# A change to a kernel

A Trainium2 kernel in Tile. Each change is traced through the code before it is run; then its result is given, and at the end why.

## The inputs

From the reference program:

~~~python
D_MODEL = 1024
BATCH = 1
SEQ = 2048
DEPTH = 1
N_MIXERS = 2
N_HEADS = 16
HEAD_DIM = D_MODEL // N_HEADS
KV_LATENT = D_MODEL // 4
IDX_HEADS = 8
IDX_DIM = 64
TOPK_MAX = 256
Q_BLOCK = 128
POOL_WINDOWS = (2, 4, 8, 16)
POOL_GROUPS = len(POOL_WINDOWS)
POOL_GROUP_DIM = D_MODEL // POOL_GROUPS
D_FF = -(-(8 * D_MODEL) // (3 * 256)) * 256
Q_COLS = N_HEADS * HEAD_DIM
QIDX_COLS = IDX_HEADS * IDX_DIM
A_IN_DIM = Q_COLS + KV_LATENT + QIDX_COLS + IDX_DIM + IDX_HEADS
N_A_LAYERS = (DEPTH + N_MIXERS - 1) // N_MIXERS
N_B_LAYERS = DEPTH // N_MIXERS
DEEPNORM_ALPHA = (2 * DEPTH) ** 0.25
DEEPNORM_BETA = (8 * DEPTH) ** -0.25
LN_EPS = 1e-5
RMS_EPS = 1e-6
kernel_name = 'hybrid_dsa_pool_deepnorm'
_drawn_inputs = setup_inputs
def setup_inputs(seed: int = 0) -> dict:
    key = jax.random.key(seed)
    ks = jax.random.split(key, 17)
    nrm = jax.random.normal
    f32 = jnp.float32
    d = D_MODEL
    return {
        'x': nrm(ks[0], (BATCH, SEQ, d), f32),
        'a_w_in': nrm(ks[1], (N_A_LAYERS, d, A_IN_DIM), f32) * d ** -0.5,
        'a_w_uk': nrm(ks[2], (N_A_LAYERS, N_HEADS, KV_LATENT, HEAD_DIM), f32) * KV_LATENT ** -0.5,
        'a_w_uv': nrm(ks[3], (N_A_LAYERS, N_HEADS, KV_LATENT, HEAD_DIM), f32) * KV_LATENT ** -0.5,
        'a_kv_norm_g': 1.0 + 0.02 * nrm(ks[4], (N_A_LAYERS, KV_LATENT), f32),
        'a_w_o': nrm(ks[5], (N_A_LAYERS, Q_COLS, d), f32) * (Q_COLS ** -0.5) * DEEPNORM_BETA,
        'b_w_in': nrm(ks[6], (N_B_LAYERS, d, d), f32) * d ** -0.5,
        'b_w_grp': nrm(ks[7], (N_B_LAYERS, POOL_GROUPS, POOL_GROUP_DIM, POOL_GROUP_DIM), f32) * POOL_GROUP_DIM ** -0.5,
        'b_scale': 1.0 + 0.1 * nrm(ks[8], (N_B_LAYERS, d), f32),
        'b_w_o': nrm(ks[9], (N_B_LAYERS, d, d), f32) * (d ** -0.5) * DEEPNORM_BETA,
        'f_w_gu': nrm(ks[10], (DEPTH, d, 2 * D_FF), f32) * d ** -0.5,
        'f_w_down': nrm(ks[11], (DEPTH, D_FF, d), f32) * (D_FF ** -0.5) * DEEPNORM_BETA,
        'ln_mix_g': 1.0 + 0.02 * nrm(ks[12], (DEPTH, d), f32),
        'ln_mix_b': 0.02 * nrm(ks[13], (DEPTH, d), f32),
        'ln_ffn_g': 1.0 + 0.02 * nrm(ks[14], (DEPTH, d), f32),
        'ln_ffn_b': 0.02 * nrm(ks[15], (DEPTH, d), f32),
    }
def setup_inputs(seed=0):
    import zlib
    import numpy as np
    out = dict(_drawn_inputs(seed))
    spreads = {}
    factors = {'a_kv_norm_g': 8.0,
     'ln_mix_g': 2.771,
     'ln_ffn_g': 8.252,
     'ln_ffn_b': 8.229,
     'ln_mix_b': 6.164}
    for name, (base, spread) in spreads.items():
        noise = np.random.default_rng([zlib.crc32(name.encode()), seed]).standard_normal(out[name].shape)
        drawn = base * np.exp(spread * noise) if base else spread * noise
        out[name] = jnp.asarray(drawn.astype(out[name].dtype))
    for name, factor in factors.items():
        out[name] = (out[name] * factor).astype(out[name].dtype)
    return out
~~~

## The kernel

This version passes the check below. Parts that the changes do not touch are left out, as marked.

~~~python
import math
from contextlib import ExitStack
import numpy as np
import concourse.bass as bass
import concourse.tile as tile
from concourse import mybir
from concourse.masks import make_identity
F32 = mybir.dt.float32
F32R = mybir.dt.float32r
F16 = mybir.dt.float16
BF16 = mybir.dt.bfloat16
I32 = mybir.dt.int32
U16 = mybir.dt.uint16
AF = mybir.ActivationFunctionType
ALU = mybir.AluOpType
AX = mybir.AxisListType
PSUM = bass.MemoryType.PSUM
DRAM = bass.MemoryType.DRAM
P = 128
D = 1024
T = 2048
KT = D // P
H = 16
HD = 64
NPAIR = H // 2
C = 256
IH = 8
TOPK = 256
DFF = 2816
NFF = DFF // P
NB = T // P
QUART = 512
NQUART = T // QUART
BPQ = QUART // P
ALPHA = 2.0 ** 0.25
NEG = -1.0e30
OFF_Q, OFF_C, OFF_QI, OFF_KI, OFF_WI = 0, 1024, 1280, 1792, 1856
WCOLS = 1056
XB = 8
ORDER = [("w", 0), ("i", 0), ("h", 0), ("i", 1), ("i", 2), ("i", 3), ("h", 3), ("h", 2), ("h", 1)]
BITS = {0: [(2, 3)], 1: [(4, 5), (6, 7)], 2: [(8, 9), (10, 11)], 3: [(12, 13), (14, 15)]}
SIGNS = {0: [], 1: [], 2: [], 3: []}
def chunks(n):
    assert n <= 1024 and n != 640
    return [(0, n)] if n <= 512 else [(0, 512), (512, n - 512)]
def wide(n):
    if n == 640:
        c = 384
    elif n <= 1024:
        return [(0, n)]
    else:
        c = {1152: 768, 1280: 768, 1408: 896, 1536: 768, 1664: 768, 1792: 896}.get(n, 1024)
    return [(0, c), (c, n - c)]
def trunk(tc, x, w_in, w_uk, w_uv, kv_g, w_o, w_gu, w_down, lm_g, lm_b, lf_g, lf_b, out, stop=99):
    nc = tc.nc
    store = nc.scalar
    es = ExitStack()
    cst = es.enter_context(tc.tile_pool(name="cst", bufs=1))
    dram = es.enter_context(tc.tile_pool(name="dram", bufs=1, space=DRAM))
    class Banks:
        def __init__(self, name, **tags):
            self.tags = tags
            self.name = name
        def __enter__(self):
            self.cm = tc.tile_pool(name=self.name, bufs=1, space=PSUM, reuse_waits="tile")
            self.pool = self.cm.__enter__()
            return self
        def __exit__(self, *a):
            return self.cm.__exit__(*a)
        def __call__(self, tag):
            n, w = self.tags[tag]
            return self.pool.tile([P, 512 * w], F32, name=tag, tag=tag, bufs=n)
    ident = cst.tile([P, P], F32, name="ident")
    make_identity(nc, ident)
    phalf = cst.tile([P, 1], F32, name="phalf")
    nc.vector.memset(phalf, -0.5)
    one = cst.tile([P, 1], F32, name="one")
    nc.vector.memset(one, 1.0)
    qis = dram.tile([2, IH * HD, T], F32, name="qis")
    qs = dram.tile([NPAIR, 2, P, T], F32, name="qs")
    ks = dram.tile([NPAIR, 2, P, T], F32, name="ks")
    vs = dram.tile([T, D], F32, name="vs")
    os_ = dram.tile([NPAIR, 2, P, T], F32, name="os_")
    hs = dram.tile([T, D], F32, name="hs")
    wkv = dram.tile([4, 2, P, D], F32, name="wkv")
    xs = dram.tile([NQUART, KT, 2, P, QUART], F32, name="xs")
    def f(ap):
        return ap.bitcast(F32)
    def split_lo(lo, src, hi, eng=None):
        (eng or nc.vector).tensor_tensor(out=lo, in0=src, in1=f(hi), op=ALU.subtract)
    def rsqrt_small(pool, var, eps, scale, tag):
        v, y, t, z = (pool.tile([P, 1], F32, name=tag + c, tag=tag + c, bufs=3) for c in "vytz")
        nc.vector.tensor_scalar(out=v, in0=var, scalar1=scale, scalar2=eps, op0=ALU.mult, op1=ALU.add)
        nc.gpsimd.tensor_tensor(out=y, in0=v, in1=phalf, op=ALU.pow)
        nc.vector.tensor_tensor(out=t, in0=y, in1=y, op=ALU.mult)
        nc.vector.tensor_tensor(out=t, in0=t, in1=v, op=ALU.mult)
        nc.vector.tensor_scalar(out=t, in0=t, scalar1=-0.5, scalar2=1.5, op0=ALU.mult, op1=ALU.add)
        nc.vector.tensor_tensor(out=z, in0=t, in1=y, op=ALU.mult)
        return z
    def wview(t, dims):
        n = int(np.prod(dims))
        pat = {2: "p (a b) -> p a b", 3: "p (a b c) -> p a b c"}[len(dims)]
        return t[:, :n].rearrange(pat, **dict(zip("abc", dims)))
    def load_split(pool, tag, dims, loads, nraw=2, nsp=2, cols=WCOLS):
        raw = pool.tile([P, cols], F32, name=tag + "raw", tag=tag + "raw", bufs=nraw)
        hi = pool.tile([P, cols], F32R, name=tag + "hi", tag=tag + "hi", bufs=nsp)
        lo = pool.tile([P, cols], F32R, name=tag + "lo", tag=tag + "lo", bufs=nsp)
        n = int(np.prod(dims))
        for fn, src in loads:
            nc.sync.dma_start(out=fn(wview(raw, dims)), in_=src)
        nc.gpsimd.tensor_scalar(out=hi[:, :n], in0=raw[:, :n], scalar1=1.0, scalar2=1.0, op0=ALU.mult, op1=ALU.mult)
        split_lo(lo[:, :n], raw[:, :n], hi[:, :n], nc.gpsimd)
        return wview(hi, dims), wview(lo, dims)
    def transposed(pool, bk, tag, src, t0, bufs, natbufs=2, spill=None):
        his, los = [], []
        for kt in range(KT):
            xn = pool.tile([P, BPQ, P], F32, name=tag + "n", tag=tag + "n", bufs=natbufs)
            nc.sync.dma_start(out=xn, in_=src[t0:t0 + QUART, kt * P:(kt + 1) * P].rearrange("(a p) c -> p a c", p=P))
            tp = bk("tp")
            for a in range(BPQ):
                nc.tensor.transpose(tp[:, a * P:(a + 1) * P], xn[:, a, :], ident)
            hi = pool.tile([P, QUART], F32R, name=tag + "h", tag=tag + "h", bufs=bufs)
            lo = pool.tile([P, QUART], F32R, name=tag + "l", tag=tag + "l", bufs=bufs)
            nc.scalar.copy(hi, tp)
            split_lo(lo, tp, hi)
            if spill is not None:
                store.dma_start(out=spill[kt, 0], in_=f(hi))
                store.dma_start(out=spill[kt, 1], in_=f(lo))
            his.append(hi)
            los.append(lo)
        return his, los
    def reloaded(pool, tag, src, bufs):
        his, los = [], []
        for kt in range(KT):
            hi = pool.tile([P, QUART], F32R, name=tag + "h", tag=tag + "h", bufs=bufs)
            lo = pool.tile([P, QUART], F32R, name=tag + "l", tag=tag + "l", bufs=bufs)
            nc.sync.dma_start(out=f(hi), in_=src[kt, 0])
            nc.sync.dma_start(out=f(lo), in_=src[kt, 1])
            his.append(hi)
            los.append(lo)
        return his, los
    def mm3(o, terms):
        n = len(terms)
        for i, (lh, ll, rh, rl) in enumerate(terms):
            nc.tensor.matmul(o, lhsT=lh, rhs=rh, start=(i == 0), stop=False)
            nc.tensor.matmul(o, lhsT=lh, rhs=rl, start=False, stop=False)
            nc.tensor.matmul(o, lhsT=ll, rhs=rh, start=False, stop=(i == n - 1))
    w3 = w_in.rearrange("(kt p) c -> p kt c", p=P)
    def kv_weights(pp):
        for i, w in enumerate((w_uk, w_uv)):
            u3 = w.rearrange("h (kt p) d -> p kt h d", p=P)
            for g in range(2):
                wh, wl = load_split(pp, "w", (2, 8, HD), [(lambda v, k=k: v[:, k], u3[:, k, 8 * g:8 * g + 8, :]) for k in range(2)])
                store.dma_start(out=wkv[2 * i + g, 0], in_=f(wh).rearrange("p a b c -> p (a b c)"))
                store.dma_start(out=wkv[2 * i + g, 1], in_=f(wl).rearrange("p a b c -> p (a b c)"))
    def kv_load(pp, i):
        hi = pp.tile([P, WCOLS], F32R, name="whi", tag="whi", bufs=2)
        lo = pp.tile([P, WCOLS], F32R, name="wlo", tag="wlo", bufs=2)
        nc.sync.dma_start(out=f(hi)[:, :D], in_=wkv[i, 0])
        nc.sync.dma_start(out=f(lo)[:, :D], in_=wkv[i, 1])
        return wview(hi, (2, 8, HD)), wview(lo, (2, 8, HD))
    def evac(pp, o, scale, dst, tok):
        hi = pp.tile([P, QUART], F32R, name="evh", tag="evh", bufs=2)
        lo = pp.tile([P, QUART], F32R, name="evl", tag="evl", bufs=2)
        if scale == 1.0:
            nc.scalar.copy(hi, o)
            split_lo(lo, o, hi)
        else:
            nc.scalar.activation(hi, o, AF.Copy, scale=scale)
            nc.vector.scalar_tensor_tensor(lo, o, scale, f(hi), op0=ALU.mult, op1=ALU.subtract)
        store.dma_start(out=dst[0, :, tok], in_=f(hi))
        store.dma_start(out=dst[1, :, tok], in_=f(lo))
    def proj_tile(pp, bk, xx, loads):
        xh, xl = xx
        wh, wl = load_split(pp, "w", (KT, P), loads)
        o = bk("mm")
        mm3(o, [(wh[:, k, :], wl[:, k, :], xh[k], xl[k]) for k in range(KT)])
        return o
    def index_part(pp, bk, st, t):
        t0 = t * QUART
        tok = slice(t0, t0 + QUART)
        xx = transposed(pp, bk, "x", x, t0, XB, spill=xs[t] if t in (1, 2) else None)
        xh, xl = xx
        kst = st["kst"]
        kc = w3[:, :, OFF_KI:OFF_KI + HD]
        o = proj_tile(pp, bk, xx, [(lambda v: v[:, :, 0:HD], kc), (lambda v: v[:, :, HD:P], kc)])
        kh = pp.tile([P, QUART], F32R, name="kh", tag="evh", bufs=2)
        nc.scalar.copy(kh, o)
        nc.vector.tensor_copy(kst[0:HD, tok], f(kh)[0:HD])
        split_lo(kst[HD:P, tok], o[HD:P], kh[HD:P])
        for j in range(IH // 2):
            c0 = OFF_QI + j * P
            o = proj_tile(pp, bk, xx, [(lambda v: v, w3[:, :, c0:c0 + P])])
            evac(pp, o, 0.125, qis[:, j * P:(j + 1) * P], tok)
        halves = [load_split(pp, "w", (4, C + IH), [
            (lambda v: v[:, :, 0:C], w3[:, hf * 4:hf * 4 + 4, OFF_C:OFF_C + C]),
            (lambda v: v[:, :, C:C + IH], w3[:, hf * 4:hf * 4 + 4, OFF_WI:OFF_WI + IH])]) for hf in range(2)]
        cth = pp.tile([P, 2, QUART], F32R, name="cth")
        ctl = pp.tile([P, 2, QUART], F32R, name="ctl")
        st["ct"] = cth, ctl
        for a in range(BPQ):
            sl = slice(a * P, (a + 1) * P)
            cb = bk("mm")
            mm3(cb[:, :C + IH], [(xh[k][:, sl], xl[k][:, sl], halves[k // 4][0][:, k % 4, :], halves[k // 4][1][:, k % 4, :]) for k in range(KT)])
            wi = st["wi"][t * BPQ + a]
            nc.vector.tensor_scalar(out=wi, in0=cb[:, C:C + IH], scalar1=float(np.float32(IH ** -0.5)), scalar2=None, op0=ALU.mult)
            sq = pp.tile([P, C], F32, name="sq", tag="cn", bufs=2)
            ss = pp.tile([P, 1], F32, name="ss", tag="ss", bufs=4)
            nc.scalar.activation(sq, cb[:, :C], AF.Square, accum_out=ss)
            rs = rsqrt_small(pp, ss, 1e-6, 1.0 / C, "rms")
            cn = pp.tile([P, C], F32, name="cn", tag="cn", bufs=2)
            nc.vector.scalar_tensor_tensor(cn, cb[:, :C], rs, st["gb"], op0=ALU.mult, op1=ALU.mult)
            tp = bk("tp")
            for k in range(2):
                nc.tensor.transpose(tp[:, k * P:(k + 1) * P], cn[:, k * P:(k + 1) * P], ident)
            tv = tp[:, :2 * P].rearrange("p (k q) -> p k q", k=2)
            nc.scalar.copy(cth[:, :, sl], tv)
            split_lo(ctl[:, :, sl], tv, cth[:, :, sl])
        return xx
    def scores(pp, bk, st, b):
        q0 = b * P
        wi = st["wi"][b]
        for h in range(IH):
            if h % 4 == 0:
                qd = pp.tile([P, 2, 4, P], F32R, name="qd", tag="qd", bufs=2)
                for e in range(2):
                    for c in range(2):
                        nc.sync.dma_start(out=f(qd)[e * HD:(e + 1) * HD, c],
                                          in_=qis[c, h * HD:(h + 4) * HD, q0:q0 + P].rearrange("(h d) t -> d h t", d=HD))
            for (w0, wn) in wide((b + 1) * P):
                o = bk("sc")
                for (s0, n) in chunks(wn):
                    for c in range(2):
                        nc.tensor.matmul(o[:, s0:s0 + n], lhsT=qd[:, c, h % 4, :], rhs=st["kst"][:, w0 + s0:w0 + s0 + n], start=(c == 0), stop=(c == 1))
                rl = pp.tile([P, 1024], F32, name="rl", tag="rl", bufs=2)
                nc.scalar.activation(rl[:, :wn], o[:, :wn], AF.Relu)
                sv = S[b][:, w0:w0 + wn]
                if h == 0:
                    nc.vector.tensor_scalar(out=sv, in0=rl[:, :wn], scalar1=wi[:, 0:1], scalar2=None, op0=ALU.mult)
                else:
                    nc.vector.scalar_tensor_tensor(sv, rl[:, :wn], wi[:, h:h + 1], sv, op0=ALU.mult, op1=ALU.add)
        dg = S[b][:, q0:q0 + P]
        nc.gpsimd.affine_select(out=dg, in_=dg, pattern=[[-1, P]], compare_op=ALU.is_ge, fill=NEG, base=0, channel_multiplier=1)
    def heads_part(pp, bk, st, t, xx):
        t0 = t * QUART
        tok = slice(t0, t0 + QUART)
        if xx is None:
            xx = reloaded(pp, "x", xs[t], XB)
        for j in range(NPAIR):
            o = proj_tile(pp, bk, xx, [(lambda v: v, w3[:, :, j * P:(j + 1) * P])])
            evac(pp, o, 0.125, qs[j], tok)
    def kv_part(pp, bk, st, t):
        t0 = t * QUART
        tok = slice(t0, t0 + QUART)
        cth, ctl = st["ct"]
        for g in range(2):
            wh, wl = kv_load(pp, g)
            for jj in range(4):
                o = bk("mm")
                w2 = slice(2 * jj, 2 * jj + 2)
                mm3(o, [(wh[:, k, w2, :], wl[:, k, w2, :], cth[:, k, :], ctl[:, k, :]) for k in range(2)])
                evac(pp, o, 1.0, ks[4 * g + jj], tok)
        for g in range(2):
            wh, wl = kv_load(pp, 2 + g)
            for a in range(BPQ):
                sl = slice(a * P, (a + 1) * P)
                o = bk("mm")
                mm3(o, [(cth[:, k, sl], ctl[:, k, sl], wh[:, k, :, :], wl[:, k, :, :]) for k in range(2)])
                ve = pp.tile([P, 512], F32, name="ve", tag="evl", bufs=2)
                nc.scalar.copy(ve, o)
                store.dma_start(out=vs[t0 + a * P:t0 + (a + 1) * P, g * 512:(g + 1) * 512], in_=ve)
    def small(tk, tag, dt=F32, m=1, bufs=2):
        return tk.tile([P, m], dt, name=tag, tag=tag, bufs=bufs)
    def col(t, i):
        return t[:, i:i + 1]
    def topk_bits(tk, grp):
        n = len(grp)
        u = []
        for b in grp:
            L = (b + 1) * P
            v = tk.tile([P, T], BF16, name="v16", tag="v16", bufs=4)
            nc.scalar.copy(v[:, :L], S[b].bitcast(BF16).rearrange("p (l two) -> p l two", two=2)[:, :, 1])
            u.append(v)
        cnt = small(tk, "cnt", m=n)
        ft = tk.tile([P, T], F32, name="ft", tag="ft", bufs=1)
        def count(data, thr):
            for i, b in enumerate(grp):
                L = (b + 1) * P
                nc.vector.tensor_scalar(out=ft.bitcast(data[i].dtype)[:, :L], in0=data[i][:, :L], scalar1=col(thr, i), scalar2=None,
                                        op0=ALU.is_ge, op1=ALU.add, accum_out=col(cnt, i))
        cand, gb_, fc, base, top, ex, scl, inv = (small(tk, k, I32, n) for k in ("cand", "gbit", "fc", "base", "top", "ex", "scl", "inv"))
        zero, exf, cf, gf, thr = (small(tk, k, F32, n) for k in ("zero", "exf", "cf", "gf", "thr"))
        nc.vector.memset(zero, 0.0)
        count(u, zero)
        nc.vector.tensor_scalar(out=gb_, in0=cnt, scalar1=float(TOPK), scalar2=-1.0, op0=ALU.is_lt, op1=ALU.mult)
        nc.vector.tensor_scalar(out=cand, in0=gb_, scalar1=-65536, scalar2=1 << 30, op0=ALU.bitwise_and, op1=ALU.bitwise_xor)
        for bit in range(30, 15, -1):
            count(u, cand.bitcast(F32))
            nc.vector.tensor_scalar(out=gb_, in0=cnt, scalar1=float(TOPK), scalar2=float(1 << bit), op0=ALU.is_lt, op1=ALU.mult)
            nxt = (1 << (bit - 1)) if bit > 16 else 0
            nc.vector.scalar_tensor_tensor(cand, gb_, nxt, cand, op0=ALU.bitwise_xor, op1=ALU.bitwise_xor)
        nc.vector.tensor_scalar(out=fc, in0=cand, scalar1=31, scalar2=65535, op0=ALU.arith_shift_right, op1=ALU.bitwise_and)
        nc.vector.tensor_tensor(out=base, in0=cand, in1=fc, op=ALU.bitwise_or)
        nc.vector.tensor_scalar(out=top, in0=base, scalar1=65535, scalar2=None, op0=ALU.bitwise_xor)
        nc.vector.tensor_scalar(out=ex, in0=cand, scalar1=0x7f800000, scalar2=None, op0=ALU.bitwise_and)
        nc.vector.tensor_scalar(out=exf, in0=ex, scalar1=-1.0, scalar2=float(277 << 23), op0=ALU.mult, op1=ALU.add)
        nc.vector.tensor_scalar(out=scl, in0=exf, scalar1=float(253 << 23), scalar2=None, op0=ALU.min)
        nc.vector.tensor_scalar(out=inv, in0=scl, scalar1=-1.0, scalar2=float(254 << 23), op0=ALU.mult, op1=ALU.add)
        basef, sclf, invf, topf = (t.bitcast(F32) for t in (base, scl, inv, top))
        lo = []
        for i, b in enumerate(grp):
            L = (b + 1) * P
            nc.vector.tensor_scalar(out=ft[:, :L], in0=S[b], scalar1=col(basef, i), scalar2=col(topf, i), op0=ALU.max, op1=ALU.min)
            v = tk.tile([P, T], U16, name="u16", tag="v16", bufs=4)
            nc.vector.tensor_scalar(out=v[:, :L], in0=ft[:, :L], scalar1=col(basef, i), scalar2=col(sclf, i), op0=ALU.subtract, op1=ALU.mult)
            lo.append(v)
        nc.vector.memset(cf, 32768.0)
        for bit in range(15, -1, -1):
            count(lo, cf)
            nc.vector.tensor_scalar(out=gf, in0=cnt, scalar1=float(TOPK), scalar2=-float(1 << bit), op0=ALU.is_lt, op1=ALU.mult)
            nxt = float(1 << (bit - 1)) if bit > 0 else 0.0
            nc.vector.scalar_tensor_tensor(cf, gf, nxt, cf, op0=ALU.add, op1=ALU.add)
        nc.vector.tensor_tensor(out=thr, in0=cf, in1=invf, op=ALU.mult)
        nc.vector.tensor_tensor(out=thr, in0=thr, in1=basef, op=ALU.add)
        for i, b in enumerate(grp):
            select(tk, b, col(thr, i), ft)
    def topk_signs(tk, b):
        L = (b + 1) * P
        ps_ = tk.tile([P, T], BF16, name="sj", tag="v16", bufs=4)
        sm, g = small(tk, "ssum", bufs=4), small(tk, "sg", I32, bufs=4)
        nf = small(tk, "nf", I32, bufs=4)
        def signs(bias):
            nc.scalar.activation(ps_[:, :L], S[b], AF.Sign, bias=bias, accum_out=sm)
        lim = float(2 * TOPK - 1 - L)
        signs(0.0)
        nc.vector.tensor_scalar(out=g, in0=sm, scalar1=lim, scalar2=-1.0, op0=ALU.is_lt, op1=ALU.mult)
        nc.vector.tensor_scalar(out=nf, in0=g, scalar1=-(1 << 30), scalar2=None, op0=ALU.bitwise_xor)
        for bit in range(30, -1, -1):
            signs(nf.bitcast(F32))
            nc.vector.tensor_scalar(out=g, in0=sm, scalar1=lim, scalar2=float(1 << bit), op0=ALU.is_lt, op1=ALU.mult)
            nxt = (1 << (bit - 1)) if bit > 0 else 0
            nc.vector.scalar_tensor_tensor(nf, g, nxt, nf, op0=ALU.bitwise_xor, op1=ALU.bitwise_xor)
        ft = tk.tile([P, T], F32, name="ft", tag="ft", bufs=1)
        fb, sgn, lo, hi, lo2, thr = (small(tk, "t" + k, I32) for k in ("fb", "sgn", "lo", "hi", "lo2", "thr"))
        cnt, dg, lo1, c1, nc_ = (small(tk, "t" + k) for k in ("cnt", "dg", "lo1", "c1", "nc"))
        nc.vector.tensor_scalar(out=fb, in0=nf, scalar1=-(1 << 31), scalar2=None, op0=ALU.bitwise_xor)
        nc.vector.tensor_scalar(out=ft[:, :L], in0=S[b], scalar1=fb.bitcast(F32), scalar2=None, op0=ALU.is_gt, op1=ALU.add, accum_out=cnt)
        nc.vector.tensor_scalar(out=sgn, in0=fb, scalar1=31, scalar2=None, op0=ALU.arith_shift_right)
        nc.vector.tensor_scalar(out=dg, in0=sgn, scalar1=2.0, scalar2=1.0, op0=ALU.mult, op1=ALU.add)
        nc.vector.scalar_tensor_tensor(dg, cnt, float(TOPK), dg, op0=ALU.is_ge, op1=ALU.mult)
        nc.vector.tensor_scalar(out=lo, in0=fb, scalar1=65535, scalar2=None, op0=ALU.bitwise_and)
        nc.vector.tensor_scalar(out=hi, in0=fb, scalar1=-65536, scalar2=None, op0=ALU.bitwise_and)
        nc.vector.tensor_tensor(out=lo1, in0=lo, in1=dg, op=ALU.add)
        nc.vector.tensor_scalar(out=c1, in0=lo1, scalar1=65536.0, scalar2=None, op0=ALU.is_ge)
        nc.vector.scalar_tensor_tensor(nc_, lo1, 0.0, c1, op0=ALU.is_lt, op1=ALU.subtract)
        nc.vector.scalar_tensor_tensor(hi, nc_, -65536.0, hi, op0=ALU.mult, op1=ALU.add)
        nc.vector.tensor_copy(lo2, lo1)
        nc.vector.tensor_scalar(out=lo2, in0=lo2, scalar1=65535, scalar2=None, op0=ALU.bitwise_and)
        nc.vector.tensor_tensor(out=thr, in0=hi, in1=lo2, op=ALU.bitwise_or)
        select(tk, b, thr.bitcast(F32), ft)
    def select(tk, b, thr, ft):
        L = (b + 1) * P
        nthr, sgn, neq, r = (small(tk, "s" + k) for k in ("nthr", "sgn", "neq", "r"))
        nc.vector.tensor_scalar(out=nthr, in0=thr, scalar1=-1.0, scalar2=None, op0=ALU.mult)
        s = tk.tile([P, T], BF16, name="s", tag="v16", bufs=4)
        u = tk.tile([P, T], BF16, name="u", tag="v16", bufs=4)
        nc.scalar.activation(s[:, :L], S[b], AF.Sign, bias=nthr, accum_out=sgn)
        nc.scalar.activation(u[:, :L], s[:, :L], AF.Square, accum_out=neq)
        nc.vector.tensor_tensor(out=r, in0=sgn, in1=neq, op=ALU.add)
        nc.vector.tensor_scalar(out=r, in0=r, scalar1=0.5, scalar2=-float(TOPK), op0=ALU.mult, op1=ALU.add)
        nc.vector.tensor_tensor_scan(ft[:, :L], one.broadcast_to([P, L]), u[:, :L], r, op0=ALU.add, op1=ALU.subtract)
        nc.vector.scalar_tensor_tensor(ft[:, :L], s[:, :L], 4096.0, ft[:, :L], op0=ALU.mult, op1=ALU.subtract)
        o0 = T - P - b * P
        nc.vector.scalar_tensor_tensor(S[b], ft[:, :L], 1.0e30, kd[:, o0:o0 + L], op0=ALU.mult, op1=ALU.min)
    class later:
        def __enter__(self):
            self.p = tc.cur_priority
            tc.cur_priority = self.p + 1000000
        def __exit__(self, *a):
            tc.cur_priority = self.p
    def attention(ap, bk, qlo, nk, nsm):
        part = max(w for b in range(qlo // P, nk // P) for _, w in wide((b + 1) * P))
        for j in range(NPAIR):
            kk = []
            for e in range(2):
                kt_ = ap.tile([P, nk], F32R, name="kk", tag="kk", bufs=4)
                for c in range(2):
                    nc.sync.dma_start(out=f(kt_)[c * HD:(c + 1) * HD], in_=ks[j, c, e * HD:(e + 1) * HD, 0:nk])
                kk.append(kt_)
            vv = ap.tile([P, nk // P, P], F32, name="vv", tag="vv", bufs=2)
            nc.sync.dma_start(out=vv, in_=vs[0:nk, j * P:(j + 1) * P].rearrange("(a p) c -> p a c", p=P))
            for g in range((nk - qlo) // 256):
                q0 = qlo + g * 256
                b0 = q0 // P
                pr = {}
                rsum = [ap.tile([P, 2], F32, name="rsum", tag="rsum", bufs=4) for _ in range(2)]
                for e in range(2):
                    slope = float(np.float32(2.0 ** (-8.0 * (2 * j + e + 1) / H)))
                    qd = ap.tile([P, 2, 256], F32R, name="aqd", tag="aqd", bufs=4)
                    for r in range(2):
                        nc.sync.dma_start(out=f(qd)[r * HD:(r + 1) * HD], in_=qs[j, :, e * HD:(e + 1) * HD, q0:q0 + 256].rearrange("c d t -> d c t"))
                    for i in range(2):
                        b = b0 + i
                        L = (b + 1) * P
                        mx = ap.tile([P, 2], F32, name="mx", tag="mx", bufs=4)
                        su = ap.tile([P, 2], F32, name="su", tag="su", bufs=4)
                        nm = ap.tile([P, 1], F32, name="nm", tag="nm", bufs=4)
                        ws = wide(L)
                        pr[e, i] = []
                        for wi_, (w0, wn) in enumerate(ws):
                            bh = ap.tile([P, part], F32, name="bh", tag="bh", bufs=3)
                            nc.gpsimd.tensor_scalar(out=bh[:, :wn], in0=S[b][:, w0:w0 + wn], scalar1=slope, scalar2=1.0, op0=ALU.mult, op1=ALU.mult)
                            sm = ap.tile([P, part], F32, name="sm", tag="sm", bufs=nsm)
                            pr[e, i].append((w0, wn, sm))
                            o = bk("mm")
                            for (s0, n) in chunks(wn):
                                for c in range(2):
                                    nc.tensor.matmul(o[:, s0:s0 + n], lhsT=qd[:, c, i * P:(i + 1) * P], rhs=kk[e][:, w0 + s0:w0 + s0 + n], start=(c == 0), stop=(c == 1))
                            nc.vector.tensor_tensor_reduce(out=sm[:, :wn], in0=o[:, :wn], in1=bh[:, :wn], scale=1.0, scalar=-3.0e38,
                                                           op0=ALU.add, op1=ALU.max, accum_out=col(mx, wi_))
                        nc.vector.tensor_reduce(out=nm, in_=mx[:, :len(ws)], axis=AX.X, op=ALU.max, negate=True)
                        for wi_, (w0, wn, sm) in enumerate(pr[e, i]):
                            nc.scalar.activation(sm[:, :wn], sm[:, :wn], AF.Exp, bias=nm, accum_out=col(su, wi_))
                        if len(ws) == 2:
                            nc.vector.tensor_tensor(out=col(su, 0), in0=col(su, 0), in1=col(su, 1), op=ALU.add)
                        nc.vector.reciprocal(col(rsum[i], e), col(su, 0))
                def prob(e, i, kb):
                    for (w0, wn, sm) in pr[e, i]:
                        if w0 <= kb * P < w0 + wn:
                            return sm[:, kb * P - w0:(kb + 1) * P - w0]
                ob = bk("oc")
                for kb2 in range(0, b0 + 2, 2):
                    for e in range(2):
                        tp = bk("tp")
                        last = kb2 == b0
                        for k in range(2):
                            for i in range(2):
                                if last and k == 1 and i == 0:
                                    continue
                                at = (k * 2 + i) * P
                                nc.tensor.transpose(tp[:, at:at + P], prob(e, i, kb2 + k), ident)
                        pt = ap.tile([P, 512], F32, name="pt", tag="pt", bufs=6)
                        if last:
                            nc.any.tensor_copy(pt[:, 0:256], tp[:, 0:256])
                            nc.any.tensor_copy(pt[:, 384:512], tp[:, 384:512])
                        else:
                            nc.any.tensor_copy(pt, tp)
                        for k in range(2):
                            kb = kb2 + k
                            lo_ = P if (last and k == 1) else 0
                            nc.tensor.matmul(ob[e * HD:(e + 1) * HD, lo_:256], lhsT=vv[:, kb, e * HD:(e + 1) * HD],
                                             rhs=pt[:, k * 256 + lo_:(k + 1) * 256], start=(kb == 0), stop=(kb == b0 + 1))
                rb = bk("tp")
                for i in range(2):
                    rr = ap.tile([P, 2, HD], F32, name="rr", tag="rr", bufs=2)
                    nc.vector.tensor_copy(rr, rsum[i].rearrange("p (e o) -> p e o", o=1).broadcast_to([P, 2, HD]))
                    nc.tensor.transpose(rb[:, i * P:(i + 1) * P], rr.rearrange("p e d -> p (e d)"), ident)
                rt = ap.tile([P, 256], F32, name="rt", tag="rt", bufs=2)
                nc.scalar.copy(rt, rb[:, :256])
                of = ap.tile([P, 256], F32, name="of", tag="of", bufs=2)
                nc.vector.tensor_tensor(out=of, in0=ob[:, :256], in1=rt, op=ALU.mult)
                oh = ap.tile([P, 256], F32R, name="oh", tag="oh", bufs=2)
                ol = ap.tile([P, 256], F32R, name="ol", tag="ol", bufs=2)
                nc.scalar.copy(oh, of)
                split_lo(ol, of, oh, nc.gpsimd)
                store.dma_start(out=os_[j, 0, :, q0:q0 + 256], in_=f(oh))
                store.dma_start(out=os_[j, 1, :, q0:q0 + 256], in_=f(ol))
    def ln_consts(pool, g, b, tag):
        gt = pool.tile([P, D], F32, name=tag + "g")
        bt = pool.tile([P, D], F32, name=tag + "b")
        nc.sync.dma_start(out=gt, in_=g[0:1, :].broadcast_to([P, D]))
        nc.sync.dma_start(out=bt, in_=b[0:1, :].broadcast_to([P, D]))
        return gt, bt
    def layer_norm(pool, r, gt, bt, tag):
        st = pool.tile([P, 2, 6], F32, name=tag + "st", tag=tag + "st", bufs=2)
        for k in range(2):
            nc.vector.bn_stats(st[:, k, :], r[:, k * 512:(k + 1) * 512])
        mv = pool.tile([P, 2], F32, name=tag + "mv", tag=tag + "mv", bufs=2)
        nc.vector.bn_aggr(mv, st.rearrange("p a b -> p (a b)"))
        rs = rsqrt_small(pool, mv[:, 1:2], 1e-5, 1.0, tag)
        nc.vector.tensor_scalar(out=r, in0=r, scalar1=mv[:, 0:1], scalar2=rs, op0=ALU.subtract, op1=ALU.mult)
        nc.vector.tensor_tensor(out=r, in0=r, in1=gt, op=ALU.mult)
        nc.vector.tensor_tensor(out=r, in0=r, in1=bt, op=ALU.add)
    def out_proj(wp, bk):
# ... lines 485 to 487 left out
        for k in range(KT):
            hi = wp.tile([P, D], F32R, name=f"woh{k}")
            lo = wp.tile([P, D], F32R, name=f"wol{k}")
            raw = wp.tile([P, D], F32, name="woraw", tag="woraw", bufs=2)
# ... lines 492 to 496 left out
        for b in range(NB):
            rows = slice(b * P, (b + 1) * P)
            oh = wp.tile([P, NPAIR, P], F32R, name="oth", tag="oth", bufs=2)
            ol = wp.tile([P, NPAIR, P], F32R, name="otl", tag="otl", bufs=2)
            nc.sync.dma_start(out=f(oh), in_=os_[:, 0, :, rows].rearrange("j p t -> p j t"))
            nc.sync.dma_start(out=f(ol), in_=os_[:, 1, :, rows].rearrange("j p t -> p j t"))
            xr = wp.tile([P, D], F32, name="xr", tag="xr", bufs=2)
            nc.sync.dma_start(out=xr, in_=x[rows, :])
            r = wp.tile([P, D], F32, name="r", tag="r", bufs=2)
# ... lines 506 to 512 left out
    PARTS = [2] * 11
    def ffn(fp, bk):
        gt, bt = ln_consts(fp, lf_g, lf_b, "lf")
        g3 = w_gu.rearrange("(kt p) c -> p kt c", p=P)
        TH = T // 2
        for half in range(2):
# ... lines 519 to 524 left out
            ya = [fp.tile([P, D], F32, name="ya", tag="ya", bufs=8) for _ in range(8)]
            f0 = 0
            for pi, npt in enumerate(PARTS):
                gs, wd = [], []
                for jj in range(npt):
# ... lines 530 to 532 left out
                    raw = fp.tile([P, D], F32, name="wdraw", tag="wdraw", bufs=1)
                    dh = fp.tile([P, D], F32R, name="wdh", tag="wdh", bufs=3)
                    dl = fp.tile([P, D], F32R, name="wdl", tag="wdl", bufs=3)
# ... lines 536 to 539 left out
                    gh = fp.tile([P, TH], F32R, name="gh", tag="gh", bufs=3)
                    gl = fp.tile([P, TH], F32R, name="gl", tag="gl", bufs=3)
                    for q in range(2):
# ... lines 543 to 547 left out
                        sl_ = fp.tile([P, QUART], F32, name="sil", tag="sil", bufs=2)
                        nc.scalar.activation(sl_, og, AF.Silu)
                        nc.vector.tensor_tensor(out=sl_, in0=sl_, in1=ou, op=ALU.mult)
                        nc.scalar.copy(gh[:, qq], sl_)
                        split_lo(gl[:, qq], sl_, gh[:, qq])
                    gs.append((gh, gl))
                for a in range(8):
                    sl = slice(a * P, (a + 1) * P)
                    for n in range(2):
                        cs = slice(n * 512, (n + 1) * 512)
                        o = bk("oc")
                        mm3(o, [(gs[jj][0][:, sl], gs[jj][1][:, sl], wd[jj][0][:, cs], wd[jj][1][:, cs]) for jj in range(npt)])
                        if pi == 0:
                            nc.scalar.copy(ya[a][:, cs], o)
                        else:
                            nc.vector.tensor_tensor(out=ya[a][:, cs], in0=o, in1=ya[a][:, cs], op=ALU.add)
                f0 += npt
            for a in range(8):
                rows = slice(t0 + a * P, t0 + (a + 1) * P)
                hr = fp.tile([P, D], F32, name="hr", tag="hr", bufs=1)
                nc.sync.dma_start(out=hr, in_=hs[rows, :])
                nc.vector.scalar_tensor_tensor(ya[a], hr, ALPHA, ya[a], op0=ALU.mult, op1=ALU.add)
                layer_norm(fp, ya[a], gt, bt, "l2")
                store.dma_start(out=out[rows, :], in_=ya[a])
    with tc.tile_pool(name="sbp", bufs=1, reuse_waits="tile") as sbp:
        kd = sbp.tile([P, T], F16, name="kd")
        S = {b: sbp.tile([P, (b + 1) * P], F32, name=f"S{b}") for b in range(8, NB)}
        with later():
            kdi = S[NB - 1].bitcast(I32)
            nc.gpsimd.iota(kdi, pattern=[[1, T]], base=-(T - P), channel_multiplier=-1)
            nc.vector.tensor_copy(kd, kdi)
        with tc.tile_pool(name="tk", bufs=1, reuse_waits="tile") as tk:
            with tc.tile_pool(name="s0p", bufs=1, reuse_waits="tile") as s0p:
                S.update({b: s0p.tile([P, (b + 1) * P], F32, name=f"S{b}") for b in range(8)})
                with later():
                    for b in range(2):
                        o0 = T - P - b * P
                        L = (b + 1) * P
                        nc.vector.tensor_copy(S[b], kd[:, o0:o0 + L])
                        dg = S[b][:, b * P:L]
                        nc.gpsimd.affine_select(out=dg, in_=dg, pattern=[[-1, P]], compare_op=ALU.is_ge, fill=NEG, base=0, channel_multiplier=1)
                with tc.tile_pool(name="pp", bufs=1, reuse_waits="tile") as pp, Banks("psp", mm=(2, 1), sc=(2, 2), tp=(2, 1)) as bk:
                    st = {"gb": pp.tile([P, C], F32, name="gb"), "kst": pp.tile([P, T], F32R, name="kst"),
                          "wi": [pp.tile([P, IH], F32, name=f"wi{b}") for b in range(NB)]}
                    nc.sync.dma_start(out=st["gb"], in_=kv_g[0:1, :].broadcast_to([P, C]))
                    done = {}
                    for what, t in ORDER:
                        if what == "w":
                            kv_weights(pp)
                        elif what == "i":
                            done[t] = index_part(pp, bk, st, t)
                            for b in range(max(2, t * BPQ), (t + 1) * BPQ):
                                scores(pp, bk, st, b)
                            kv_part(pp, bk, st, t)
                            with later():
                                for grp in BITS[t]:
                                    topk_bits(tk, grp)
                                for b in SIGNS[t]:
                                    topk_signs(tk, b)
                        else:
                            heads_part(pp, bk, st, t, done[t] if t in (0, 3) else None)
                if stop > 1:
                    with tc.tile_pool(name="ap0", bufs=1, reuse_waits="tile") as ap, Banks("psa", mm=(2, 2), tp=(2, 1), oc=(2, 1)) as bk:
                        attention(ap, bk, 0, 1024, 10)
            if stop > 2:
                with tc.tile_pool(name="ap1", bufs=1, reuse_waits="tile") as ap, Banks("psb", mm=(2, 2), tp=(2, 1), oc=(2, 1)) as bk:
                    attention(ap, bk, 1024, 1536, 12)
        if stop > 3:
            with tc.tile_pool(name="ap2", bufs=1, reuse_waits="tile") as ap, Banks("psc", mm=(2, 2), tp=(2, 1), oc=(2, 1)) as bk:
                attention(ap, bk, 1536, 2048, 14)
    if stop > 4:
        with tc.tile_pool(name="wp", bufs=1, reuse_waits="tile") as wp, Banks("psw", mm=(4, 1)) as bk:
            out_proj(wp, bk)
    if stop > 5:
        with tc.tile_pool(name="fp", bufs=1, reuse_waits="tile") as fp, Banks("psf", mm=(4, 1), tp=(2, 1), oc=(2, 1)) as bk:
            ffn(fp, bk)
    es.close()
_INS = ['x', 'a_w_in', 'a_w_uk', 'a_w_uv', 'a_kv_norm_g', 'a_w_o', 'f_w_gu', 'f_w_down', 'ln_mix_g', 'ln_mix_b', 'ln_ffn_g', 'ln_ffn_b']
def program(stop=99):
    import concourse.bacc as bacc
    nc = bacc.Bacc("TRN2", target_bir_lowering=False, num_devices=1)
    shapes = dict(x=(T, D), a_w_in=(D, 1864), a_w_uk=(H, C, HD), a_w_uv=(H, C, HD), a_kv_norm_g=(1, C), a_w_o=(D, D),
                  f_w_gu=(D, 2 * DFF), f_w_down=(DFF, D), ln_mix_g=(1, D), ln_mix_b=(1, D), ln_ffn_g=(1, D), ln_ffn_b=(1, D))
    aps = [nc.dram_tensor("in_" + k, shapes[k], F32, kind="ExternalInput").ap() for k in _INS]
    out = nc.dram_tensor("out_0", (T, D), F32, kind="ExternalOutput").ap()
    with tile.TileContext(nc, schedule_with_timeline_sim=True) as tc:
        trunk(tc, *aps, out, stop=stop)
    return nc, shapes
def kernel(**inputs):
    from concourse.bass_utils import run_bass_kernel_spmd
    nc, shapes = program()
    arrays = {"in_" + k: np.ascontiguousarray(inputs[k]).reshape(shapes[k]) for k in _INS}
    r = run_bass_kernel_spmd(nc, [arrays], core_ids=[0])
    return r.results[0]["out_0"].reshape(1, T, D)
~~~

## The check

Each version is built for the chip and then run in the instruction-level simulator with its race detector on. The run must end, and the outputs must be finite and agree with the reference within bounds. A version can fail by a data race, a semaphore race, a deadlock, NaN or inf, wrong values, a read of memory that it has not written, or a refusal by the build. The simulator fills memory that was never written with NaN and refuses most reads of bytes that still belong to an earlier tile. Tile gives a tile its slot at its first write; tiles of one tag take their slots in the order in which the code first writes them, while other ready work may be reordered; a deadlock over slots is found when the kernel is built. The race detector takes semaphore waits and drains, with what follows from them, as order. Queue order serves between TensorE's matmuls and transposes, except in the row-tile case below; on another engine it does not order a compute instruction's write after an earlier compute instruction's read, whatever the distance. It also counts as data races, when nothing orders them, two engines on one PSUM bank and 32-partition quadrant, reads included; two matmuls from different row tiles of one tiling mode into one bank and quadrant; and two Pool instructions in which different Q7 cores both read or both write the same 16 partitions, the cores being counted from each operand's start partition. A wait on an engine's compute instruction covers its earlier compute instructions. Most reads of SBUF or PSUM bytes last written under another tensor's name are refused, padding included.

## Change 1, to the kernel above

~~~diff
--- before.py
+++ after.py
@@ -37,7 +37,7 @@
 OFF_Q, OFF_C, OFF_QI, OFF_KI, OFF_WI = 0, 1024, 1280, 1792, 1856
 WCOLS = 1056
 XB = 8
-ORDER = [("w", 0), ("i", 0), ("h", 0), ("i", 1), ("i", 2), ("i", 3), ("h", 3), ("h", 2), ("h", 1)]
+ORDER = "i0 w0 k0 h0 i1 k1 i2 k2 i3 k3 h3 h2 h1".split()
 BITS = {0: [(2, 3)], 1: [(4, 5), (6, 7)], 2: [(8, 9), (10, 11)], 3: [(12, 13), (14, 15)]}
 SIGNS = {0: [], 1: [], 2: [], 3: []}
 def chunks(n):
@@ -101,7 +101,7 @@
         n = int(np.prod(dims))
         pat = {2: "p (a b) -> p a b", 3: "p (a b c) -> p a b c"}[len(dims)]
         return t[:, :n].rearrange(pat, **dict(zip("abc", dims)))
-    def load_split(pool, tag, dims, loads, nraw=2, nsp=2, cols=WCOLS):
+    def load_split(pool, tag, dims, loads, nraw=3, nsp=2, cols=WCOLS):
         raw = pool.tile([P, cols], F32, name=tag + "raw", tag=tag + "raw", bufs=nraw)
         hi = pool.tile([P, cols], F32R, name=tag + "hi", tag=tag + "hi", bufs=nsp)
         lo = pool.tile([P, cols], F32R, name=tag + "lo", tag=tag + "lo", bufs=nsp)
@@ -111,14 +111,21 @@
         nc.gpsimd.tensor_scalar(out=hi[:, :n], in0=raw[:, :n], scalar1=1.0, scalar2=1.0, op0=ALU.mult, op1=ALU.mult)
         split_lo(lo[:, :n], raw[:, :n], hi[:, :n], nc.gpsimd)
         return wview(hi, dims), wview(lo, dims)
-    def transposed(pool, bk, tag, src, t0, bufs, natbufs=2, spill=None):
+    def transposed(pool, bk, tag, src, t0, bufs, natbufs=2, nat=None, spill=None):
         his, los = [], []
         for kt in range(KT):
-            xn = pool.tile([P, BPQ, P], F32, name=tag + "n", tag=tag + "n", bufs=natbufs)
-            nc.sync.dma_start(out=xn, in_=src[t0:t0 + QUART, kt * P:(kt + 1) * P].rearrange("(a p) c -> p a c", p=P))
+            if nat is not None:
+                if kt % 4 == 0:
+                    for a in range(BPQ):
+                        nc.sync.dma_start(out=nat[a][:, kt * P:(kt + 4) * P], in_=src[t0 + a * P:t0 + (a + 1) * P, kt * P:(kt + 4) * P])
+                xn = [nat[a][:, kt * P:(kt + 1) * P] for a in range(BPQ)]
+            else:
+                xt = pool.tile([P, BPQ, P], F32, name=tag + "n", tag=tag + "n", bufs=natbufs)
+                nc.sync.dma_start(out=xt, in_=src[t0:t0 + QUART, kt * P:(kt + 1) * P].rearrange("(a p) c -> p a c", p=P))
+                xn = [xt[:, a, :] for a in range(BPQ)]
             tp = bk("tp")
             for a in range(BPQ):
-                nc.tensor.transpose(tp[:, a * P:(a + 1) * P], xn[:, a, :], ident)
+                nc.tensor.transpose(tp[:, a * P:(a + 1) * P], xn[a], ident)
             hi = pool.tile([P, QUART], F32R, name=tag + "h", tag=tag + "h", bufs=bufs)
             lo = pool.tile([P, QUART], F32R, name=tag + "l", tag=tag + "l", bufs=bufs)
             nc.scalar.copy(hi, tp)
@@ -146,13 +153,17 @@
             nc.tensor.matmul(o, lhsT=lh, rhs=rl, start=False, stop=False)
             nc.tensor.matmul(o, lhsT=ll, rhs=rh, start=False, stop=(i == n - 1))
     w3 = w_in.rearrange("(kt p) c -> p kt c", p=P)
-    def kv_weights(pp):
+    def kv_weights():
         for i, w in enumerate((w_uk, w_uv)):
             u3 = w.rearrange("h (kt p) d -> p kt h d", p=P)
             for g in range(2):
-                wh, wl = load_split(pp, "w", (2, 8, HD), [(lambda v, k=k: v[:, k], u3[:, k, 8 * g:8 * g + 8, :]) for k in range(2)])
-                store.dma_start(out=wkv[2 * i + g, 0], in_=f(wh).rearrange("p a b c -> p (a b c)"))
-                store.dma_start(out=wkv[2 * i + g, 1], in_=f(wl).rearrange("p a b c -> p (a b c)"))
+                raw, hi, lo = S[7 + g][:, :D], S[9][:, :D].bitcast(F32R), S[10][:, :D].bitcast(F32R)
+                for k in range(2):
+                    nc.sync.dma_start(out=wview(raw, (2, 8, HD))[:, k], in_=u3[:, k, 8 * g:8 * g + 8, :])
+                nc.scalar.copy(hi, raw)
+                split_lo(lo, raw, hi)
+                store.dma_start(out=wkv[2 * i + g, 0], in_=f(hi))
+                store.dma_start(out=wkv[2 * i + g, 1], in_=f(lo))
     def kv_load(pp, i):
         hi = pp.tile([P, WCOLS], F32R, name="whi", tag="whi", bufs=2)
         lo = pp.tile([P, WCOLS], F32R, name="wlo", tag="wlo", bufs=2)
@@ -160,14 +171,12 @@
         nc.sync.dma_start(out=f(lo)[:, :D], in_=wkv[i, 1])
         return wview(hi, (2, 8, HD)), wview(lo, (2, 8, HD))
     def evac(pp, o, scale, dst, tok):
+        raw = pp.tile([P, QUART], F32, name="evr", tag="evr", bufs=2)
         hi = pp.tile([P, QUART], F32R, name="evh", tag="evh", bufs=2)
         lo = pp.tile([P, QUART], F32R, name="evl", tag="evl", bufs=2)
-        if scale == 1.0:
-            nc.scalar.copy(hi, o)
-            split_lo(lo, o, hi)
-        else:
-            nc.scalar.activation(hi, o, AF.Copy, scale=scale)
-            nc.vector.scalar_tensor_tensor(lo, o, scale, f(hi), op0=ALU.mult, op1=ALU.subtract)
+        nc.scalar.activation(raw, o, AF.Copy, scale=scale)
+        nc.scalar.copy(hi, raw)
+        nc.gpsimd.tensor_tensor(out=lo, in0=raw, in1=f(hi), op=ALU.subtract)
         store.dma_start(out=dst[0, :, tok], in_=f(hi))
         store.dma_start(out=dst[1, :, tok], in_=f(lo))
     def proj_tile(pp, bk, xx, loads):
@@ -179,7 +188,8 @@
     def index_part(pp, bk, st, t):
         t0 = t * QUART
         tok = slice(t0, t0 + QUART)
-        xx = transposed(pp, bk, "x", x, t0, XB, spill=xs[t] if t in (1, 2) else None)
+        n0 = 8 if t == 1 else 12
+        xx = transposed(pp, bk, "x", x, t0, XB, nat=[S[b] for b in range(n0, n0 + 4)], spill=xs[t] if t in (1, 2) else None)
         xh, xl = xx
         kst = st["kst"]
         kc = w3[:, :, OFF_KI:OFF_KI + HD]
@@ -380,6 +390,7 @@
             tc.cur_priority = self.p
     def attention(ap, bk, qlo, nk, nsm):
         part = max(w for b in range(qlo // P, nk // P) for _, w in wide((b + 1) * P))
+        pcopy = nc.scalar.copy if nk < T else nc.any.tensor_copy
         for j in range(NPAIR):
             kk = []
             for e in range(2):
@@ -393,7 +404,8 @@
                 q0 = qlo + g * 256
                 b0 = q0 // P
                 pr = {}
-                rsum = [ap.tile([P, 2], F32, name="rsum", tag="rsum", bufs=4) for _ in range(2)]
+                su = ap.tile([P, 2, 2, 2], F32, name="su", tag="su", bufs=2)
+                rsum = ap.tile([P, 4], F32, name="rsum", tag="rsum", bufs=2)
                 for e in range(2):
                     slope = float(np.float32(2.0 ** (-8.0 * (2 * j + e + 1) / H)))
                     qd = ap.tile([P, 2, 256], F32R, name="aqd", tag="aqd", bufs=4)
@@ -403,7 +415,6 @@
                         b = b0 + i
                         L = (b + 1) * P
                         mx = ap.tile([P, 2], F32, name="mx", tag="mx", bufs=4)
-                        su = ap.tile([P, 2], F32, name="su", tag="su", bufs=4)
                         nm = ap.tile([P, 1], F32, name="nm", tag="nm", bufs=4)
                         ws = wide(L)
                         pr[e, i] = []
@@ -420,10 +431,16 @@
                                                            op0=ALU.add, op1=ALU.max, accum_out=col(mx, wi_))
                         nc.vector.tensor_reduce(out=nm, in_=mx[:, :len(ws)], axis=AX.X, op=ALU.max, negate=True)
                         for wi_, (w0, wn, sm) in enumerate(pr[e, i]):
-                            nc.scalar.activation(sm[:, :wn], sm[:, :wn], AF.Exp, bias=nm, accum_out=col(su, wi_))
-                        if len(ws) == 2:
-                            nc.vector.tensor_tensor(out=col(su, 0), in0=col(su, 0), in1=col(su, 1), op=ALU.add)
-                        nc.vector.reciprocal(col(rsum[i], e), col(su, 0))
+                            nc.scalar.activation(sm[:, :wn], sm[:, :wn], AF.Exp, bias=nm, accum_out=su[:, i, e, wi_:wi_ + 1])
+                one_ = [len(wide((b0 + i + 1) * P)) == 1 for i in range(2)]
+                if all(one_):
+                    nc.vector.reciprocal(rsum.rearrange("p (i e o) -> p i e o", i=2, o=1), su[:, :, :, 0:1])
+                else:
+                    for i in range(2):
+                        if one_[i]:
+                            nc.vector.memset(su[:, i, :, 1:2], 0.0)
+                    nc.vector.tensor_reduce(out=rsum, in_=su.rearrange("p i e w -> p (i e) w"), axis=AX.X, op=ALU.add)
+                    nc.vector.reciprocal(rsum, rsum)
                 def prob(e, i, kb):
                     for (w0, wn, sm) in pr[e, i]:
                         if w0 <= kb * P < w0 + wn:
@@ -441,10 +458,10 @@
                                 nc.tensor.transpose(tp[:, at:at + P], prob(e, i, kb2 + k), ident)
                         pt = ap.tile([P, 512], F32, name="pt", tag="pt", bufs=6)
                         if last:
-                            nc.any.tensor_copy(pt[:, 0:256], tp[:, 0:256])
-                            nc.any.tensor_copy(pt[:, 384:512], tp[:, 384:512])
+                            pcopy(pt[:, 0:256], tp[:, 0:256])
+                            pcopy(pt[:, 384:512], tp[:, 384:512])
                         else:
-                            nc.any.tensor_copy(pt, tp)
+                            pcopy(pt, tp)
                         for k in range(2):
                             kb = kb2 + k
                             lo_ = P if (last and k == 1) else 0
@@ -453,7 +470,7 @@
                 rb = bk("tp")
                 for i in range(2):
                     rr = ap.tile([P, 2, HD], F32, name="rr", tag="rr", bufs=2)
-                    nc.vector.tensor_copy(rr, rsum[i].rearrange("p (e o) -> p e o", o=1).broadcast_to([P, 2, HD]))
+                    nc.vector.tensor_copy(rr, rsum[:, 2 * i:2 * i + 2].rearrange("p (e o) -> p e o", o=1).broadcast_to([P, 2, HD]))
                     nc.tensor.transpose(rb[:, i * P:(i + 1) * P], rr.rearrange("p e d -> p (e d)"), ident)
                 rt = ap.tile([P, 256], F32, name="rt", tag="rt", bufs=2)
                 nc.scalar.copy(rt, rb[:, :256])
@@ -573,9 +590,10 @@
         kd = sbp.tile([P, T], F16, name="kd")
         S = {b: sbp.tile([P, (b + 1) * P], F32, name=f"S{b}") for b in range(8, NB)}
         with later():
-            kdi = S[NB - 1].bitcast(I32)
-            nc.gpsimd.iota(kdi, pattern=[[1, T]], base=-(T - P), channel_multiplier=-1)
-            nc.vector.tensor_copy(kd, kdi)
+            kdi = S[NB - 5].bitcast(I32)
+            for k in range(2):
+                nc.gpsimd.iota(kdi[:, :T // 2], pattern=[[1, T // 2]], base=k * T // 2 - (T - P), channel_multiplier=-1)
+                nc.vector.tensor_copy(kd[:, k * T // 2:(k + 1) * T // 2], kdi[:, :T // 2])
         with tc.tile_pool(name="tk", bufs=1, reuse_waits="tile") as tk:
             with tc.tile_pool(name="s0p", bufs=1, reuse_waits="tile") as s0p:
                 S.update({b: s0p.tile([P, (b + 1) * P], F32, name=f"S{b}") for b in range(8)})
@@ -591,29 +609,30 @@
                           "wi": [pp.tile([P, IH], F32, name=f"wi{b}") for b in range(NB)]}
                     nc.sync.dma_start(out=st["gb"], in_=kv_g[0:1, :].broadcast_to([P, C]))
                     done = {}
-                    for what, t in ORDER:
-                        if what == "w":
-                            kv_weights(pp)
-                        elif what == "i":
+                    for what, t in ((o[0], int(o[1])) for o in ORDER):
+                        if what == "i":
                             done[t] = index_part(pp, bk, st, t)
                             for b in range(max(2, t * BPQ), (t + 1) * BPQ):
                                 scores(pp, bk, st, b)
-                            kv_part(pp, bk, st, t)
                             with later():
                                 for grp in BITS[t]:
                                     topk_bits(tk, grp)
                                 for b in SIGNS[t]:
                                     topk_signs(tk, b)
+                        elif what == "w":
+                            kv_weights()
+                        elif what == "k":
+                            kv_part(pp, bk, st, t)
                         else:
                             heads_part(pp, bk, st, t, done[t] if t in (0, 3) else None)
                 if stop > 1:
-                    with tc.tile_pool(name="ap0", bufs=1, reuse_waits="tile") as ap, Banks("psa", mm=(2, 2), tp=(2, 1), oc=(2, 1)) as bk:
+                    with tc.tile_pool(name="ap0", bufs=1, reuse_waits="tile") as ap, Banks("psa", mm=(2, 2), tp=(3, 1), oc=(1, 1)) as bk:
                         attention(ap, bk, 0, 1024, 10)
             if stop > 2:
-                with tc.tile_pool(name="ap1", bufs=1, reuse_waits="tile") as ap, Banks("psb", mm=(2, 2), tp=(2, 1), oc=(2, 1)) as bk:
+                with tc.tile_pool(name="ap1", bufs=1, reuse_waits="tile") as ap, Banks("psb", mm=(2, 2), tp=(3, 1), oc=(1, 1)) as bk:
                     attention(ap, bk, 1024, 1536, 12)
         if stop > 3:
-            with tc.tile_pool(name="ap2", bufs=1, reuse_waits="tile") as ap, Banks("psc", mm=(2, 2), tp=(2, 1), oc=(2, 1)) as bk:
+            with tc.tile_pool(name="ap2", bufs=1, reuse_waits="tile") as ap, Banks("psc", mm=(2, 2), tp=(3, 1), oc=(1, 1)) as bk:
                 attention(ap, bk, 1536, 2048, 14)
     if stop > 4:
         with tc.tile_pool(name="wp", bufs=1, reuse_waits="tile") as wp, Banks("psw", mm=(4, 1)) as bk:
~~~

### Trace

1. The diff, in order.
- `ORDER` becomes strings; `w` moves after i0 and `k` becomes its own stage.
- `load_split` takes `nraw=3`, so tag `wraw` gets a third slot.
- `transposed` gains `nat`: S tiles replace the tag `xn`.
- `kv_weights` stages through S[7], S[8], S[9] and S[10].
- `evac` adds tag `evr` and moves the low part to Pool.
- `index_part` passes S[8..11] or S[12..15] as `nat`.
- `attention`: `pcopy`, one `su` [P,2,2,2] and one `rsum` [P,4] per query group.
- `kd` is built in two halves through S[11].
- PSUM tags become tp=(3,1), oc=(1,1).

2. Stage order. The parsed list is i0, w0, k0, h0, i1, k1, i2, k2, i3, k3, h3, h2, h1. Does any stage read before its producer? `kv_part(0)` reads `wkv`, written by w0 just before. `st["ct"]` is replaced by each `index_part`; each k_t stands before i_{t+1}, so `cth` and `ctl` of the right quarter are read, and the write of the next quarter waits for the readers of the one slot. h0 uses `done[0]` before i1 takes the eight `xh` slots, and h3 uses `done[3]` before h2 reloads. h2 and h1 read `xs[2]` and `xs[1]`, spilled in i2 and i1. Every read has an earlier writer.

3. `nat` bounds. For t=0, n0=12, so S[12..15], widths 1664 to 2048. At kt=0 four DMAs fill columns 0:512 of each, rows t0+a*128; at kt=4 they fill 512:1024. Trip kt=3 reads 384:512, kt=7 reads 896:1024. For t=1, S[8] has 1152 columns, enough for 1024. The operand is [128,128] F32 in SBUF, as the old `xn[:, a, :]` was. The transposed contents are the same.

4. Do `nat` uses clobber scores? i1 uses S[8..11]; their scores are first written in i2, where `nat` is S[12..15]. i3 uses S[12..15] again, then `scores` overwrites b=12..15: h=0 writes `sv` over all of `wide(L)`, later heads read it back. Those writes follow the transposes of `nat` in program order on the same tiles, so the tracked write-after-read dependencies apply. The top-k calls read an S tile only after its scores, and after i1 the live tiles are S[0..7].

5. `kv_weights`. S[7] has exactly 1024 columns, S[8] 1152, S[9] 1280, S[10] 1408; D=1024 fits all. Trip (i=0,g=0): two DMAs fill raw in S[7] (k=0: 0:512, k=1: 512:1024), ScalarE rounds into S[9], VectorE subtracts into S[10], two DMAs store to `wkv[0]`. Trip (0,1) uses S[8] and reuses S[9] and S[10], so the copy must follow the store's read; both touch the same tile, and the dependency is tracked. The last trip (1,1) stores `wkv[3]`. Views under another dtype are still the same tensor, so no foreign name arises. `S` is bound before the call. S[7] scores come in i1 and i1's `nat` fills S[8..11], both after w0.

6. `kd`. k=0: base -1920 into columns 0:1024; k=1: 1024-1920=-896 into 1024:2048. The value at column c is c-1920-p, as before, an integer no larger than 2047 in size, exact in F16. S[11] has 1536 columns. The second iota overwrites what the first `tensor_copy` reads; the same tile orders it. Could the late priority hang i1, whose DMA into S[11] waits for `kd`? The iotas and copies depend on nothing in i1, so the cycle never closes.

7. `evac`. ScalarE reads PSUM `o` into `raw`, rounds `raw` into `hi`; Pool subtracts `f(hi)` from `raw`, both SBUF from partition 0. The Trainium skill forbids Pool in PSUM, and no operand lies there. hi+lo again equals scale*o to F32R precision. The tags `evh` and `evl` are shared with `kh` and `ve`, still in code order.

8. Space during pp, in bytes.
- cst 576. sbp: 4096 + 100*512 = 55296. s0p: 36*512 = 18432.
- tk: 16384 + 8192 + 18 small tags * 2 * 32 = 25728.
- pp: gb, kst, wi 9728; wraw 12672; whi and wlo 16896; xh and xl 32768; evr, evh, evl 12288; cth, ctl 8192; cn 2048; ss and rms 512; qd 8192; rl 8192: 111488.
- Sum 211520 against about 212,800. It fits with about 1,300 left.

The default `nraw` may also reach ffn, whose calls are partly left out; no verdict is drawn there.

9. `su` and `rsum`. Group b0=0: L=128, 256, both single, so `reciprocal` takes [P,2,2,1] to [P,2,2,1], reading only column w=0, which all four Exp instructions wrote. Group b0=4: L=640 is split at 384, L=768 is whole; i=1 gets `memset(su[:, 1, :, 1:2])`, and the reduce [P,4,2] to [P,4] reads eight written values. b0=6: 896 and 1024 are single. From b0=8 to 14 both are split, so Exp writes all eight. No unwritten byte is read. Index 2*i+e in `rsum` matches `rsum[:, 2 * i:2 * i + 2]`, shape [P,2].

10. Ordering of the new Vector writes. Could the `memset` touch a recycled `su` slot before its former reader ends? Slot reuse goes through release of the earlier tile, which depends on all accessors, and the pool carries `reuse_waits="tile"`. The in-place `reciprocal` on `rsum` is element for element, with its read-after-write dependency on the reduce tracked.

11. PSUM: 2*2 + 3 + 1 = 8 banks. With one `oc` slot, does the next group's `ob` wait on something behind it? The slot is freed by `of`, which needs `rt`, hence `rb`, a `tp` tile first written before any of the next group's `tp` tiles. `rb` needs `rsum`, whose inputs are this group's Exp results. `sm` demand is at most 8 per group against 10, 12 and 14. No loop of waits. `pcopy` as `nc.scalar.copy` reads `tp`, a PSUM tile ScalarE may read, and writes `pt` columns 0:256 and 384:512; the last matmul with `lo_`=128 reads 384:512 only.

12. Weighing. No step found a fault. The riskiest access is the staging through live score tiles, S[9] and S[10] above all, closed by the position of w0 before i1 and by the full rewrite in `sv`. The SBUF count is tight, about 1,300 bytes under the limit. The forecast is that this version builds, runs and agrees with the reference; the remaining doubt is the thin space margin and the lines left out in ffn.

Verdict before the run: it passes the check (chance of passing: 86 in 100).

### Result

The version passed the check.

## Why change 1 passed

A near version read memory that it had not written, or went out of bounds:

~~~text
RuntimeError: Attempt to read data for sbuf tensor su_7358 (id: 1238) accessed memory that's potentially conflicting with
  - xh_6806 (line 142, 
~~~

From that version to this one:

~~~diff
--- before.py
+++ after.py
@@ -437,6 +437,7 @@
                     nc.vector.reciprocal(rsum.rearrange("p (i e o) -> p i e o", i=2, o=1), su[:, :, :, 0:1])
                 else:
-                    if one_[0]:
-                        nc.vector.memset(su[:, 0, :, 1:2], 0.0)
+                    for i in range(2):
+                        if one_[i]:
+                            nc.vector.memset(su[:, i, :, 1:2], 0.0)
                     nc.vector.tensor_reduce(out=rsum, in_=su.rearrange("p i e w -> p (i e) w"), axis=AX.X, op=ALU.add)
                     nc.vector.reciprocal(rsum, rsum)
~~~

The easiest place to break is the fused sum. `su` holds two partial sums per (i, e), but a block whose `wide` gives one piece writes only column 0. The `tensor_reduce` over `su.rearrange("p i e w -> p (i e) w")` reads all eight values.

The only mixed group is b0=4. L=640 splits at 384, so `one_[0]` is false; L=768 is one piece, so `one_[1]` is true. Column 1 of `su[:, 1]` then has no Exp to write it. This version's `for i in range(2)` with `if one_[i]:` issues `nc.vector.memset(su[:, 1, :, 1:2], 0.0)` before the reduce. Groups b0=0, 2 and 6 take the `all(one_)` branch and read column 0 only; groups 8 to 14 write both columns.

The near version tested `one_[0]` alone, cleared nothing at b0=4, and the reduce read unwritten bytes. The message names `su_7358` and older `xh_6806` bytes, likely left in space that the closed `pp` pool had used; the message does not name the reading instruction, which is likely this reduce. The deciding rule is the check's: most reads of SBUF or PSUM bytes last written under another tensor's name are refused. The kernel before the change was protected by `if len(ws) == 2`, which read column 1 only when written.

On a chip. No chip run of this version is shown, and a pass in the simulator leaves that open.

The trace in hindsight. Step 9 decided it: it ran b0=4, saw `i=1 gets` the memset, and counted eight written values before the reduce. Recounted, the widths, the 211520-byte sum, the eight PSUM banks and the demand of 8 `sm` tiles all hold. Step 12 ranked the staging in S[9] and S[10] as riskiest; the near run failed at `su` instead, which step 9 had closed. Step 8 left the `nraw` default in ffn open because its calls are partly left out; the pass settles that it builds, along with the thin space margin.

To carry over. When per-block partial sums are merged into one tile and reduced together, list which columns each block writes and run every mixed group, since a fill guarded by one block's width can miss the other's unwritten column.
